# A change to a kernel

A Trainium2 kernel in Tile. Each change is traced through the code before it is run; then its result is given, and at the end why.

## The inputs

From the reference program:

~~~python
D_MODEL = 1024
BATCH = 1
SEQ = 1024
DEPTH = 1
N_META = 16
CHUNK = 128
PAD = CHUNK - N_META
CONF_WIDTH = D_MODEL
CONF_KERNEL = 31
SSM_INNER = 2 * D_MODEL
SSM_HEAD_DIM = 64
SSM_HEADS = SSM_INNER // SSM_HEAD_DIM
SSM_GROUPS = 4
SSM_STATE = 128
SSM_CONV = 7
XBC_WIDTH = SSM_INNER + 2 * SSM_GROUPS * SSM_STATE
N_BRANCHES = 2
N_EXPERTS = 16
CAPACITY_FACTOR = 2
EXPERT_FF = 2 * D_MODEL
OFF_CONF = 0
OFF_Z = OFF_CONF + 2 * CONF_WIDTH
OFF_XBC = OFF_Z + SSM_INNER
OFF_DT = OFF_XBC + XBC_WIDTH
OFF_GATE = OFF_DT + 2 * SSM_HEADS
IN_WIDTH = OFF_GATE + N_BRANCHES * D_MODEL
EPS = 1e-6
kernel_name = "hybrid_conformer_ssd_ecmoe_encoder"
_drawn_inputs = setup_inputs
def setup_inputs(seed: int = 0) -> dict:
    key = jax.random.key(seed)
    ks = jax.random.split(key, 24)
    f32 = jnp.float32
    nrm = lambda k, shape, scale: jax.random.normal(k, shape, f32) * scale
    gain = lambda k, shape: 1.0 + 0.02 * jax.random.normal(k, shape, f32)
    L = DEPTH
    dt0 = jnp.exp(jax.random.uniform(ks[10], (L, 2, SSM_HEADS), f32, np.log(1e-3), np.log(1e-1)))
    dt_bias = dt0 + jnp.log(-jnp.expm1(-dt0))
    a_log = jnp.log(jax.random.uniform(ks[11], (L, 2, SSM_HEADS), f32, 1.0, 16.0))
    return {
        "x": jax.random.normal(ks[0], (BATCH, SEQ, D_MODEL), f32),
        "meta_tokens": nrm(ks[1], (N_META, D_MODEL), 1.0),
        "w_norm_mix": gain(ks[2], (L, D_MODEL)),
        "w_in": nrm(ks[3], (L, D_MODEL, IN_WIDTH), D_MODEL ** -0.5),
        "w_conf_dw": nrm(ks[4], (L, CONF_KERNEL, CONF_WIDTH), CONF_KERNEL ** -0.5),
        "b_conf_dw": nrm(ks[5], (L, CONF_WIDTH), 0.02),
        "conf_ln_g": gain(ks[6], (L, CONF_WIDTH)),
        "conf_ln_b": nrm(ks[7], (L, CONF_WIDTH), 0.02),
        "w_conf_out": nrm(ks[8], (L, CONF_WIDTH, D_MODEL), CONF_WIDTH ** -0.5),
        "w_ssm_conv": nrm(ks[9], (L, SSM_CONV, XBC_WIDTH), SSM_CONV ** -0.5),
        "b_ssm_conv": nrm(ks[12], (L, XBC_WIDTH), 0.02),
        "ssm_dt_bias": dt_bias,
        "ssm_a_log": a_log,
        "ssm_d": gain(ks[13], (L, SSM_HEADS)),
        "w_ssm_norm": gain(ks[14], (L, SSM_INNER)),
        "w_ssm_out": nrm(ks[15], (L, SSM_INNER, D_MODEL), SSM_INNER ** -0.5),
        "w_out": nrm(ks[16], (L, D_MODEL, D_MODEL), D_MODEL ** -0.5),
        "w_norm_ffn": gain(ks[17], (L, D_MODEL)),
        "w_router": nrm(ks[18], (L, D_MODEL, N_EXPERTS), D_MODEL ** -0.5),
        "w_exp_gate": nrm(ks[19], (L, N_EXPERTS, D_MODEL, EXPERT_FF), D_MODEL ** -0.5),
        "w_exp_up": nrm(ks[20], (L, N_EXPERTS, D_MODEL, EXPERT_FF), D_MODEL ** -0.5),
        "w_exp_down": nrm(ks[21], (L, N_EXPERTS, EXPERT_FF, D_MODEL), EXPERT_FF ** -0.5),
        "w_norm_final": gain(ks[22], (D_MODEL,)),
    }
def setup_inputs(seed=0):
    import zlib
    import numpy as np
    out = dict(_drawn_inputs(seed))
    spreads = {}
    factors = {'w_norm_mix': 2.868,
     'b_conf_dw': 4.038,
     'conf_ln_g': 5.467,
     'conf_ln_b': 7.576,
     'b_ssm_conv': 3.067,
     'ssm_d': 124.592,
     'w_ssm_norm': 4.429,
     'w_norm_ffn': 4.205,
     'w_norm_final': 22.52}
    for name, (base, spread) in spreads.items():
        noise = np.random.default_rng([zlib.crc32(name.encode()), seed]).standard_normal(out[name].shape)
        drawn = base * np.exp(spread * noise) if base else spread * noise
        out[name] = __import__('jax').numpy.asarray(drawn.astype(out[name].dtype))
    for name, factor in factors.items():
        out[name] = (out[name] * factor).astype(out[name].dtype)
    return out
~~~

## The kernel

This version passes the check below.

~~~python
from contextlib import ExitStack
import concourse.bass as bass
import concourse.tile as tile
from concourse import mybir
from concourse._compat import with_exitstack
F32 = mybir.dt.float32
FR = mybir.dt.float32r
BF = mybir.dt.bfloat16
F16 = mybir.dt.float16
I32 = mybir.dt.int32
AF = mybir.ActivationFunctionType
OP = mybir.AluOpType
AX = mybir.AxisListType
PSUM = bass.MemoryType.PSUM
DRAM = bass.MemoryType.DRAM
P = 128
D = 1024
NMETA = 16
T = 1040
KD = 8
H = 32
GR = 4
HG = 8
NE = 16
CAP = 130
FF = 2048
EPS = 1e-6
TK = 31
TS = 7
TOK = [(0, 16)] + [(16 + 128 * i, 128) for i in range(8)]
NTT = len(TOK)
NCH = [(0, 348), (348, 346), (694, 346)]
OFF_Z, OFF_XBC, OFF_DT, OFF_GATE = 2048, 4096, 7168, 7232
@with_exitstack
def tile_block(ctx, tc, x, meta_tokens, w_norm_mix, w_in, w_conf_dw, b_conf_dw, conf_ln_g, conf_ln_b,
               w_conf_out, w_ssm_conv, b_ssm_conv, ssm_dt_bias, ssm_a_log, ssm_d, w_ssm_norm, w_ssm_out,
               w_out, w_norm_ffn, w_router, w_exp_gate, w_exp_up, w_exp_down, w_norm_final, out, dbg=None):
    nc = tc.nc
    pe, act, dve, pool = nc.tensor, nc.scalar, nc.vector, nc.gpsimd
    def dump(name, ap, dst=None):
        if dbg is not None and name in dbg:
            d = dbg[name]
            nc.sync.dma_start(d if dst is None else dst(d), ap)
    dram = ctx.enter_context(tc.tile_pool(name="dram", bufs=1, space=DRAM))
    xbc_d = dram.tile([24, P, T], F32, name="xbc_d")
    conf_d = dram.tile([KD, P, T], F32, name="conf_d")
    gate_d = dram.tile([16, P, T], F32, name="gate_d")
    yz_d = dram.tile([16, P, T], F32, name="yz_d")
    xk_d = dram.tile([NTT, P, 20 * P], F32, name="xk_d")
    cs_d = dram.tile([64, T], F32, name="cs_d")
    hn_d = dram.tile([T, 2, D], F16, name="hn_d")
    h2_d = dram.tile([T, D], F32, name="h2_d")
    consts = ctx.enter_context(tc.tile_pool(name="consts", bufs=1))
    ident = consts.tile([P, P], F32, name="ident")
    ones = consts.tile([P, P], F32, name="ones")
    tri = {k: consts.tile([P, P], F32, name=f"tri_{k}") for k in ("le", "ge", "gt", "lt")}
    pool.memset(ones, 1.0)
    def tri_mask(dst, base, sign):
        pool.affine_select(out=dst, in_=ones, compare_op=OP.is_ge, fill=0.0, base=base,
                           pattern=[[sign, P]], channel_multiplier=-sign)
    tri_mask(tri["le"], 0, 1)
    tri_mask(tri["ge"], 0, -1)
    tri_mask(tri["lt"], -1, 1)
    tri_mask(tri["gt"], -1, -1)
    dve.tensor_mul(ident, tri["le"], tri["ge"])
    eps = consts.tile([P, 1], F32, name="eps")
    dve.memset(eps, EPS)
    cp = consts.tile([P, KD, 36], F32, name="cp")
    sp = consts.tile([P, 24, 8], F32, name="sp")
    d2 = consts.tile([P, 16], F32, name="d2")
    dtb = consts.tile([64, 1], F32, name="dtb")
    aneg = consts.tile([64, 1], F32, name="aneg")
    dtw = consts.tile([P, NTT, 2, 64], F32, name="dtw")
    ncs = consts.tile([P, NTT, 64], F32, name="ncs")
    etot = consts.tile([P, NTT, 64], F32, name="etot")
    ssq = consts.tile([P, T], F32, name="ssq")
    nc.sync.dma_start(dtb, ssm_dt_bias[0].rearrange("d (h o) -> (d h) o", o=1))
    nc.sync.dma_start(aneg, ssm_a_log[0].rearrange("d (h o) -> (d h) o", o=1))
    act.activation(out=aneg, in_=aneg, func=AF.Exp)
    dve.tensor_scalar_mul(aneg, aneg, -1.0)
    pool.memset(ssq, 0.0)
    def mm3(ps, wh, wl, xh, xl, K):
        for k in range(K):
            pe.matmul(ps, wh(k), xh(k), start=(k == 0), stop=False)
            pe.matmul(ps, wh(k), xl(k), start=False, stop=False)
            pe.matmul(ps, wl(k), xh(k), start=False, stop=(k == K - 1))
    def rsqrt_mean(dst, src, n):
        act.activation(out=dst, in_=src, func=AF.Sqrt, scale=1.0 / n, bias=eps[:dst.shape[0]])
        dve.reciprocal(dst, dst)
    wstack = ctx.enter_context(ExitStack())
    wraw = wstack.enter_context(tc.tile_pool(name="wraw", bufs=3))
    wsp = wstack.enter_context(tc.tile_pool(name="wsp", bufs=2))
    mps = wstack.enter_context(tc.tile_pool(name="mps", bufs=3, space=PSUM))
    def load_w(w, col0, K, ncol=P):
        t = wraw.tile([P, KD, P], F32, name="wr")
        nc.sync.dma_start(t[:, :K, :ncol], w[:, col0:col0 + ncol].rearrange("(k p) c -> p k c", p=P))
        return t
    def split_w(raw, K=KD):
        wh = wsp.tile([P, KD, P], FR, name="wh")
        wl = wsp.tile([P, KD, P], FR, name="wl")
        r = raw[:, :K]
        act.activation(out=wh[:, :K], in_=r, func=AF.Copy)
        dve.tensor_sub(wl[:, :K], r, wh[:, :K].bitcast(F32))
        return wh, wl
    with tc.tile_pool(name="upool", bufs=1) as upool, tc.tile_pool(name="stage", bufs=2) as stage:
        def wtile(col0):
            return split_w(load_w(w_in[0], col0, KD))
        uh = upool.tile([P, KD, T], FR, name="uh")
        ul = upool.tile([P, KD, T], FR, name="ul")
        with tc.tile_pool(name="a_sb", bufs=2) as sb, tc.tile_pool(name="a_ps", bufs=4, space=PSUM) as aps:
            wmix = sb.tile([P, D], F32, name="wmix", bufs=1)
            nc.scalar.dma_start(wmix, w_norm_mix[0].partition_broadcast(P))
            xts = []
            for c, (t0, L) in enumerate(TOK):
                xt = sb.tile([P, D], F32, name="xt", bufs=4)
                eng = nc.scalar if c % 2 else nc.sync
                eng.dma_start(xt[:L], meta_tokens if c == 0 else x[0, t0 - 16:t0 - 16 + L])
                scr = sb.tile([P, D], F32, name="scr")
                ss = sb.tile([P, 1], F32, name="ss")
                act.activation(out=scr[:L], in_=xt[:L], func=AF.Square, accum_out=ss[:L])
                rsqrt_mean(ss[:L], ss[:L], D)
                dve.scalar_tensor_tensor(xt[:L], xt[:L], ss[:L], wmix[:L], op0=OP.mult, op1=OP.mult)
                for q in range(2):
                    ps = aps.tile([P, 4, P], F32, name="tp")
                    for j in range(4):
                        k = 4 * q + j
                        pe.transpose(ps[:, j, :L], xt[:L, k * P:(k + 1) * P], ident[:L, :L])
                    uu = uh[:, 4 * q:4 * q + 4, t0:t0 + L]
                    act.activation(out=uu, in_=ps[:, :, :L], func=AF.Copy)
                    dve.tensor_sub(ul[:, 4 * q:4 * q + 4, t0:t0 + L], ps[:, :, :L], uu.bitcast(F32))
            prow = sb.tile([36, D], F32, name="prow", bufs=1)
            nc.gpsimd.dma_start(prow[:TK], w_conf_dw[0])
            nc.gpsimd.dma_start(prow[31:32], b_conf_dw)
            nc.gpsimd.dma_start(prow[32:33], conf_ln_g)
            nc.gpsimd.dma_start(prow[33:34], conf_ln_b)
            nc.gpsimd.dma_start(prow[34:36], w_ssm_norm[0].rearrange("(r c) -> r c", r=2))
            srow = sb.tile([8, 3 * D], F32, name="srow", bufs=1)
            nc.gpsimd.dma_start(srow[:TS], w_ssm_conv[0])
            nc.gpsimd.dma_start(srow[7:8], b_ssm_conv)
            db = sb.tile([P, H], F32, name="db", bufs=1)
            nc.gpsimd.dma_start(db, ssm_d[0].partition_broadcast(P))
            for hh in range(2):
                dve.tensor_copy(d2[64 * hh:64 * hh + 64], db[64 * hh:64 * hh + 64, hh::2])
            ps = aps.tile([P, KD, 36], F32, name="tp")
            for j in range(KD):
                pe.transpose(ps[:, j], prow[:, j * P:(j + 1) * P], ident[:36, :36])
            dve.tensor_copy(cp, ps)
            ps = aps.tile([P, 24, 8], F32, name="tp")
            for j in range(24):
                pe.transpose(ps[:, j], srow[:, j * P:(j + 1) * P], ident[:8, :8])
            dve.tensor_copy(sp, ps)
        def proj(wsplit, t0, n):
            ps = mps.tile([P, 512], F32, name="mm")
            wh, wl = wsplit
            mm3(ps[:, :n], lambda k: wh[:, k, :], lambda k: wl[:, k, :],
                lambda k: uh[:, k, t0:t0 + n], lambda k: ul[:, k, t0:t0 + n], KD)
            return ps[:, :n]
        with tc.tile_pool(name="b1", bufs=2) as b1, tc.tile_pool(name="b1ps", bufs=2, space=PSUM) as b1ps:
            def do_dt():
                w = split_w(load_w(w_in[0], OFF_DT, KD))
                tt = [b1.tile([64, T], F32, name=f"dt{i}", bufs=1) for i in range(4)]
                v, e, s, s2 = tt
                for t0, n in NCH:
                    ps = proj(w, t0, n)
                    act.activation(out=v[:, t0:t0 + n], in_=ps[:64], func=AF.Identity, bias=dtb)
                act.activation(out=e, in_=v, func=AF.Abs)
                act.activation(out=e, in_=e, func=AF.Exp, scale=-1.0)
                dve.tensor_scalar_add(s, e, 2.0)
                dve.reciprocal(s, s)
                dve.tensor_mul(s, s, e)
                dve.tensor_mul(s2, s, s)
                dve.tensor_scalar(e, s2, 1.0 / 17, 1.0 / 15, op0=OP.mult, op1=OP.add)
                dve.tensor_mul(e, e, s2)
                for m in (13, 11, 9, 7, 5, 3):
                    dve.scalar_tensor_tensor(e, e, 1.0 / m, s2, op0=OP.add, op1=OP.mult)
                dve.scalar_tensor_tensor(e, e, 1.0, s, op0=OP.add, op1=OP.mult)
                dve.tensor_scalar_max(v, v, 0.0)
                dve.scalar_tensor_tensor(v, e, 2.0, v, op0=OP.mult, op1=OP.add)
                dump("dt", v)
                dve.tensor_scalar_mul(s, v, aneg)
                cst = b1.tile([P, NTT, 64], F32, name="cst", bufs=1)
                at = b1.tile([P, NTT, 64], F32, name="at", bufs=1)
                pool.memset(at[:, 0], 0.0)
                pool.memset(dtw[:, 0], 0.0)
                for c, (t0, L) in enumerate(TOK):
                    ps = b1ps.tile([P, 2, 64], F32, name="dtp")
                    pe.transpose(ps[:L, 0], v[:, t0:t0 + L], ident[:64, :64])
                    pe.transpose(ps[:L, 1], s[:, t0:t0 + L], ident[:64, :64])
                    act.activation(out=dtw[:L, c, 0], in_=ps[:L, 0], func=AF.Copy)
                    act.activation(out=at[:L, c], in_=ps[:L, 1], func=AF.Copy)
                def cums(lf, lb, fin):
                    for d, l in ((0, lf), (1, lb)):
                        ps = b1ps.tile([P, NTT, 32], F32, name="dtp")
                        pe.matmul(ps, l, at[:, :, 32 * d:32 * d + 32], start=True, stop=True)
                        fin(ps, slice(32 * d, 32 * d + 32))
                def fin_cs(ps, h):
                    act.activation(out=cst[:, :, h], in_=ps, func=AF.Copy)
                    dve.tensor_scalar_mul(ncs[:, :, h], ps, -1.0)
                def fin_dec(ps, h):
                    w_ = dtw[:, :, 1, h]
                    act.activation(out=w_, in_=ps, func=AF.Exp)
                    dve.tensor_mul(w_, w_, dtw[:, :, 0, h])
                def fin_tot(ps, h):
                    act.activation(out=etot[:, :, h], in_=ps, func=AF.Exp)
                cums(tri["le"], tri["ge"], fin_cs)
                cums(tri["gt"], tri["lt"], fin_dec)
                cums(ones, ones, fin_tot)
                for c, (t0, L) in enumerate(TOK):
                    ps = b1ps.tile([64, P], F32, name="dtp")
                    pe.transpose(ps[:, :L], cst[:L, c], ident[:L, :L])
                    act.activation(out=e[:, t0:t0 + L], in_=ps[:, :L], func=AF.Copy)
                nc.gpsimd.dma_start(cs_d, e)
            def do_xbc(j, w):
                pre = b1.tile([P, T + 6], F32, name="pre")
                pool.memset(pre[:, 0:3], 0.0)
                pool.memset(pre[:, T + 3:T + 6], 0.0)
                for t0, n in NCH:
                    ps = proj(w, t0, n)
                    act.activation(out=pre[:, 3 + t0:3 + t0 + n], in_=ps, func=AF.Copy)
                po = b1.tile([P, T], F32, name="po")
                act.activation(out=po, in_=pre[:, 0:T], func=AF.Identity, scale=sp[:, j, 0:1], bias=sp[:, j, 7:8])
                for m in range(1, TS):
                    dve.scalar_tensor_tensor(po, pre[:, m:m + T], sp[:, j, m:m + 1], po, op0=OP.mult, op1=OP.add)
                act.activation(out=po, in_=po, func=AF.Silu)
                nc.gpsimd.dma_start(xbc_d[j], po)
                if j < 20:
                    xt = b1.tile([P, NTT, P], F32, name="xt")
                    for c0 in (0, 1, 5):
                        cs = range(c0, min(c0 + 4, NTT)) if c0 else range(1)
                        ps = b1ps.tile([P, 4, P], F32, name="xtp")
                        for c in cs:
                            t0, L = TOK[c]
                            pe.transpose(ps[:L, c - c0], po[:, t0:t0 + L], ident)
                        L = TOK[c0][1]
                        act.activation(out=xt[:L, c0:c0 + len(cs)], in_=ps[:L, :len(cs)], func=AF.Copy)
                    cols = slice(j * P, j * P + P)
                    nc.gpsimd.dma_start(xk_d[0, :NMETA, cols], xt[:NMETA, 0])
                    nc.gpsimd.dma_start(xk_d[1:, :, cols].rearrange("c p n -> p c n"), xt[:, 1:])
            def do_conf(j, wa, wg):
                ci = b1.tile([P, T + 30], F32, name="ci")
                pool.memset(ci[:, 0:15], 0.0)
                pool.memset(ci[:, T + 15:T + 30], 0.0)
                for t0, n in NCH:
                    pg = proj(wg, t0, n)
                    sg = b1.tile([P, 348], F32, name="sg")
                    act.activation(out=sg[:, :n], in_=pg, func=AF.Sigmoid)
                    pa = proj(wa, t0, n)
                    dve.tensor_mul(ci[:, 15 + t0:15 + t0 + n], pa, sg[:, :n])
                co = b1.tile([P, T], F32, name="co")
                act.activation(out=co, in_=ci[:, 0:T], func=AF.Identity, scale=cp[:, j, 0:1], bias=cp[:, j, 31:32])
                for m in range(1, TK):
                    dve.scalar_tensor_tensor(co, ci[:, m:m + T], cp[:, j, m:m + 1], co, op0=OP.mult, op1=OP.add)
                nc.gpsimd.dma_start(conf_d[j], co)
            do_dt()
            for i in range(8):
                do_conf(i, wtile(i * P), wtile(D + i * P))
                for j in range(3 * i, 3 * i + 3):
                    do_xbc(j, wtile(OFF_XBC + j * P))
        dump("xbc", xbc_d)
        dump("conf", conf_d)
        with tc.tile_pool(name="s1", bufs=1) as s1, tc.tile_pool(name="s2", bufs=2) as s2, \
                tc.tile_pool(name="sps", bufs=1, space=PSUM) as sps:
            def gate_tile(j):
                w = wtile(OFF_GATE + j * P)
                st = stage.tile([P, T], F32, name="st")
                for t0, n in NCH:
                    ps = proj(w, t0, n)
                    act.activation(out=st[:, t0:t0 + n], in_=ps, func=AF.Sigmoid)
                nc.gpsimd.dma_start(gate_d[j], st)
            def z_tile(j, y):
                w = wtile(OFF_Z + j * P)
                st = stage.tile([P, T], F32, name="st")
                for t0, n in NCH:
                    ps = proj(w, t0, n)
                    act.activation(out=st[:, t0:t0 + n], in_=ps, func=AF.Silu)
                dve.tensor_mul(st, st, y)
                nc.gpsimd.dma_start(yz_d[j], st)
                sq = stage.tile([P, T], F32, name="sq", bufs=1)
                act.activation(out=sq, in_=st, func=AF.Square)
                pool.tensor_add(ssq, ssq, sq)
            fill = [(gate_tile, j, None) for j in range(16)]
            def filler():
                if fill:
                    f, j, y = fill.pop(0)
                    f(j) if y is None else f(j, y)
            def group(g):
                h0 = HG * g
                xs = [s1.tile([P, T], F32, name=f"xs{i}") for i in range(4)]
                Bt = s1.tile([P, T], F32, name="Bt")
                Ct = s1.tile([P, T], F32, name="Ct")
                for i in range(4):
                    nc.scalar.dma_start(xs[i], xbc_d[4 * g + i])
                nc.scalar.dma_start(Bt, xbc_d[16 + g])
                nc.scalar.dma_start(Ct, xbc_d[20 + g])
                Sb = s1.tile([P, 8, 512], F32, name="Sb")
                def bc(t, L):
                    return t[:L].unsqueeze(2).to_broadcast([L, HG, 64])
                def tok_major(c):
                    L = TOK[c][1]
                    xk = s2.tile([P, 512], F32, name="xk", bufs=3)
                    Bk = s2.tile([P, P], F32, name="Bk", bufs=3)
                    nc.scalar.dma_start(xk[:L], xk_d[c, :L, 512 * g:512 * g + 512])
                    nc.scalar.dma_start(Bk[:L], xk_d[c, :L, 2048 + P * g:2048 + P * g + P])
                    return xk, Bk
                def scaled(xk, c, d, w):
                    L = TOK[c][1]
                    o = s2.tile([P, 512], F32, name="xw", bufs=4)
                    pool.tensor_mul(o[:L].rearrange("p (h q) -> p h q", q=64),
                                    xk[:L].rearrange("p (h q) -> p h q", q=64),
                                    bc(dtw[:, c, w, 32 * d + h0:32 * d + h0 + HG], L))
                    return o
                def state(xB, c, d, prev, dst):
                    L = TOK[c][1]
                    xw = scaled(xB[0], c, d, 1)
                    ps = sps.tile([P, 512], F32, name="st_ps")
                    pe.matmul(ps, xB[1][:L], xw[:L], start=True, stop=True)
                    if prev is None:
                        act.activation(out=dst, in_=ps, func=AF.Copy)
                    else:
                        tmp = s2.tile([P, 512], F32, name="stmp", bufs=1)
                        pool.tensor_mul(tmp.rearrange("p (h q) -> p h q", q=64),
                                        prev.rearrange("p (h q) -> p h q", q=64),
                                        bc(etot[:, c, 32 * d + h0:32 * d + h0 + HG], P))
                        dve.tensor_add(dst, ps, tmp)
                for c in range(8, 0, -1):
                    xB = tok_major(c)
                    state(xB, c, 1, Sb[:, c] if c < 8 else None, Sb[:, c - 1])
                    if c % 2 == 0:
                        filler()
                Sf = None
                for c, (t0, L) in enumerate(TOK):
                    xB = tok_major(c)
                    rows, Es = [], []
                    for d in range(2):
                        row = s2.tile([P, HG, P], F32, name="row", bufs=3)
                        E = s2.tile([P, HG, P], F32, name="E")
                        nc.sync.dma_start(row[:, :, :L],
                                          cs_d[32 * d + h0:32 * d + h0 + HG, t0:t0 + L].partition_broadcast(P))
                        for j in range(HG):
                            hh = 32 * d + h0 + j
                            dve.tensor_scalar(E[:L, j, :L], row[:L, j, :L], ncs[:L, c, hh:hh + 1], 0.0,
                                              op0=OP.add, op1=OP.min)
                        act.activation(out=E[:L, :, :L], in_=E[:L, :, :L], func=AF.Exp)
                        if c != 8 * d:
                            act.activation(out=row[:, :, :L], in_=row[:, :, :L], func=AF.Exp)
                            dve.tensor_mul(row[:, :, :L], row[:, :, :L],
                                           Ct[:, t0:t0 + L].unsqueeze(1).to_broadcast([P, HG, L]))
                        rows.append(row)
                        Es.append(E)
                    ps = sps.tile([P, P], F32, name="cb")
                    pe.matmul(ps[:L, :L], Bt[:, t0:t0 + L], Ct[:, t0:t0 + L], start=True, stop=True)
                    cbm = s2.tile([P, 2, P], F32, name="cbm")
                    dve.tensor_mul(cbm[:L, 0, :L], ps[:L, :L], tri["le"][:L, :L])
                    dve.tensor_mul(cbm[:L, 1, :L], ps[:L, :L], tri["ge"][:L, :L])
                    for d in range(2):
                        Ed = Es[d][:L, :, :L]
                        dve.tensor_mul(Ed, Ed, cbm[:L, d, :L].unsqueeze(1).to_broadcast([L, HG, L]))
                    xd = [scaled(xB[0], c, 0, 0), scaled(xB[0], c, 1, 0)]
                    py = sps.tile([P, 4, P], F32, name="py", bufs=2)
                    for i in range(4):
                        terms = []
                        for d in range(2):
                            terms.append((xd[d], Es[d], L))
                        if c > 0:
                            terms.append((Sf, rows[0], P))
                        if c < 8:
                            terms.append((Sb[:, c], rows[1], P))
                        for q, (lt, rt, K) in enumerate(terms):
                            for hh in range(2):
                                j = 2 * i + hh
                                pe.matmul(py[64 * hh:64 * hh + 64, i, :L], lt[:K, 64 * j:64 * j + 64],
                                          rt[:K, j, :L], start=(q == 0), stop=(q == len(terms) - 1),
                                          skip_group_check=True)
                    for i in range(4):
                        xx = xs[i][:, t0:t0 + L]
                        dve.scalar_tensor_tensor(xx, xx, d2[:, 4 * g + i:4 * g + i + 1], py[:, i, :L],
                                                 op0=OP.mult, op1=OP.add)
                    if c < 8:
                        Sn = s2.tile([P, 512], F32, name="Sf")
                        state(xB, c, 0, Sf, Sn)
                        Sf = Sn
                    filler()
                return xs
            for g in range(GR):
                ys = group(g)
                for i in range(4):
                    dump(f"y{4 * g + i}", ys[i])
                while fill and g < GR - 1 and len(fill) > 8 * (GR - 1 - g):
                    filler()
                for i in range(4):
                    z_tile(4 * g + i, ys[i])
            while fill:
                filler()
        dump("gate", gate_d)
        dump("yz", yz_d)
    right = ctx.enter_context(ExitStack())
    accp = right.enter_context(tc.tile_pool(name="accp", bufs=1, side="right"))
    acc = accp.tile([P, KD, T], F32, name="acc")
    with tc.tile_pool(name="cpool", bufs=1) as cpool, tc.tile_pool(name="lnps", bufs=1, space=PSUM) as lnps:
        rs = cpool.tile([P, T], F32, name="rs")
        mean = cpool.tile([P, T], F32, name="mean")
        cc = cpool.tile([P, KD, T], F32, name="cc")
        def ones_sum(pss, src, first, last):
            for (t0, n), ps in zip(NCH, pss):
                pe.matmul(ps[:, :n], ones, src[:, t0:t0 + n], start=first, stop=last)
        def sums():
            return [lnps.tile([P, 512], F32, name=f"ln{i}") for i in range(3)]
        def conf_norm():
            for j in range(KD):
                nc.scalar.dma_start(cc[:, j], conf_d[j])
            pss = sums()
            for j in range(KD):
                ones_sum(pss, cc[:, j], j == 0, j == KD - 1)
            for (t0, n), ps in zip(NCH, pss):
                act.activation(out=mean[:, t0:t0 + n], in_=ps[:, :n], func=AF.Copy, scale=1.0 / D)
            pss = sums()
            for j in range(KD):
                dve.tensor_sub(cc[:, j], cc[:, j], mean)
                sq = cpool.tile([P, T], F32, name="lsq")
                act.activation(out=sq, in_=cc[:, j], func=AF.Square)
                ones_sum(pss, sq, j == 0, j == KD - 1)
            for (t0, n), ps in zip(NCH, pss):
                rsqrt_mean(mean[:, t0:t0 + n], ps[:, :n], D)
            for j in range(KD):
                dve.tensor_mul(cc[:, j], cc[:, j], mean)
                act.activation(out=cc[:, j], in_=cc[:, j], func=AF.Silu, scale=cp[:, j, 32:33], bias=cp[:, j, 33:34])
        with tc.tile_pool(name="yp", bufs=2) as yp:
            for g in range(GR):
                yh = yp.tile([P, 4, T], FR, name="yh")
                yl = yp.tile([P, 4, T], FR, name="yl", bufs=1)
                for i in range(4):
                    j = 4 * g + i
                    st = yp.tile([P, T], F32, name="yst")
                    nc.scalar.dma_start(st, yz_d[j])
                    w = cp[:, j % 8, 34 + j // 8:35 + j // 8]
                    act.activation(out=yh[:, i], in_=st, func=AF.Copy, scale=w)
                    dve.scalar_tensor_tensor(yl[:, i], st, w, yh[:, i].bitcast(F32), op0=OP.mult, op1=OP.subtract)
                for e in range(KD):
                    wh, wl = split_w(load_w(w_ssm_out[0, 512 * g:512 * g + 512], e * P, 4), 4)
                    for t0, n in NCH:
                        ps = mps.tile([P, 512], F32, name="mm")
                        mm3(ps[:, :n], lambda k: wh[:, k, :], lambda k: wl[:, k, :],
                            lambda k: yh[:, k, t0:t0 + n], lambda k: yl[:, k, t0:t0 + n], 4)
                        a_ = acc[:, e, t0:t0 + n]
                        if g == 0:
                            act.activation(out=a_, in_=ps[:, :n], func=AF.Copy)
                        else:
                            dve.tensor_add(a_, ps[:, :n], a_)
                if g == 0:
                    pss = sums()
                    ones_sum(pss, ssq, True, True)
                    for (t0, n), ps in zip(NCH, pss):
                        rsqrt_mean(rs[:, t0:t0 + n], ps[:, :n], 2 * D)
                    conf_norm()
        with tc.tile_pool(name="chl", bufs=1) as chl, tc.tile_pool(name="gst", bufs=2) as gst:
            ch = chl.tile([P, KD, T], FR, name="ch")
            cl = chl.tile([P, KD, T], FR, name="cl")
            for j in range(KD):
                act.activation(out=ch[:, j], in_=cc[:, j], func=AF.Copy)
                dve.tensor_sub(cl[:, j], cc[:, j], ch[:, j].bitcast(F32))
            for e in range(KD):
                gt = gst.tile([P, 2, T], F32, name="gt")
                nc.scalar.dma_start(gt[:, 0], gate_d[e])
                nc.scalar.dma_start(gt[:, 1], gate_d[8 + e])
                dve.tensor_mul(gt[:, 1], gt[:, 1], rs)
                dve.tensor_mul(acc[:, e], acc[:, e], gt[:, 1])
                wh, wl = split_w(load_w(w_conf_out[0], e * P, KD))
                for t0, n in NCH:
                    ps = mps.tile([P, 512], F32, name="mm")
                    mm3(ps[:, :n], lambda k: wh[:, k, :], lambda k: wl[:, k, :],
                        lambda k: ch[:, k, t0:t0 + n], lambda k: cl[:, k, t0:t0 + n], KD)
                    dve.tensor_mul(gt[:, 0, t0:t0 + n], ps[:, :n], gt[:, 0, t0:t0 + n])
                dve.tensor_add(acc[:, e], acc[:, e], gt[:, 0])
                dump("m", acc[:, e], dst=lambda d: d[e])
    wstack.close()
    rt = ctx.enter_context(tc.tile_pool(name="rt", bufs=1))
    aff = rt.tile([P, NTT, NE], F32, name="aff")
    aux = rt.tile([P, NTT, NE, 5], BF, name="aux")
    sx = rt.tile([P, 2], F32, name="sx")
    with tc.tile_pool(name="mhl", bufs=1) as mhl, tc.tile_pool(name="wo", bufs=1) as wop, \
            tc.tile_pool(name="eps_", bufs=2, space=PSUM) as eps_:
        mh = mhl.tile([P, KD, T], FR, name="mh")
        ml = mhl.tile([P, KD, T], FR, name="ml")
        woh = wop.tile([P, KD, D], FR, name="woh")
        wol = wop.tile([P, KD, D], FR, name="wol")
        for k in range(KD):
            wr = wop.tile([P, D], F32, name="wor", bufs=3)
            nc.sync.dma_start(wr, w_out[0, k * P:k * P + P])
            act.activation(out=woh[:, k], in_=wr, func=AF.Copy)
            dve.tensor_sub(wol[:, k], wr, woh[:, k].bitcast(F32))
            act.activation(out=mh[:, k], in_=acc[:, k], func=AF.Copy)
            dve.tensor_sub(ml[:, k], acc[:, k], mh[:, k].bitcast(F32))
        right.close()
        with tc.tile_pool(name="et", bufs=2, side="right") as et:
            wffn = et.tile([P, D], F32, name="wffn", bufs=1)
            nc.scalar.dma_start(wffn, w_norm_ffn[0].partition_broadcast(P))
            wabs = et.tile([P, D], F32, name="wabs", bufs=1)
            act.activation(out=wabs, in_=wffn, func=AF.Abs)
            dve.tensor_reduce(out=sx[:, 0:1], in_=wabs, axis=AX.X, op=OP.max)
            dve.tensor_scalar(sx[:, 0:1], sx[:, 0:1], 32.0, 2.0 ** -110, op0=OP.mult, op1=OP.max)
            sxi = sx.bitcast(I32)
            dve.tensor_scalar(sxi[:, 0:1], sxi[:, 0:1], 23, 23, op0=OP.logical_shift_right, op1=OP.logical_shift_left)
            dve.tensor_scalar(sxi[:, 1:2], sxi[:, 0:1], -1.0, float(268 << 23), op0=OP.mult, op1=OP.add)
            dve.tensor_scalar(sxi[:, 0:1], sxi[:, 0:1], float(14 << 23), None, op0=OP.subtract)
            wr_ = et.tile([P, KD, NE], F32, name="wrt", bufs=1)
            nc.scalar.dma_start(wr_, w_router[0].rearrange("(k p) e -> p k e", p=P))
            for c, (t0, L) in enumerate(TOK):
                xt = et.tile([P, D], F32, name="xt")
                nc.scalar.dma_start(xt[:L], meta_tokens if c == 0 else x[0, t0 - 16:t0 - 16 + L])
                for q in range(2):
                    ps = eps_.tile([P, 512], F32, name="wps")
                    cols = slice(512 * q, 512 * q + 512)
                    mm3(ps, lambda k: mh[:, k, t0:t0 + P], lambda k: ml[:, k, t0:t0 + P],
                        lambda k: woh[:, k, cols], lambda k: wol[:, k, cols], KD)
                    dve.tensor_add(xt[:L, cols], ps[:L], xt[:L, cols])
                nc.gpsimd.dma_start(h2_d[t0:t0 + L], xt[:L])
                hn = et.tile([P, D], F32, name="hn")
                ss = et.tile([P, 1], F32, name="ss")
                act.activation(out=hn[:L], in_=xt[:L], func=AF.Square, accum_out=ss[:L])
                rsqrt_mean(ss[:L], ss[:L], D)
                dve.scalar_tensor_tensor(hn[:L], xt[:L], ss[:L], wffn[:L], op0=OP.mult, op1=OP.mult)
                hhl = et.tile([P, 2, D], F16, name="hhl")
                act.activation(out=hhl[:L, 0], in_=hn[:L], func=AF.Copy, scale=sx[:L, 1:2])
                dve.scalar_tensor_tensor(hhl[:L, 1], hn[:L], sx[:L, 1:2], hhl[:L, 0], op0=OP.mult, op1=OP.subtract)
                nc.gpsimd.dma_start(hn_d[t0:t0 + L], hhl[:L])
                dump("hn", hn[:L], dst=lambda d: d[t0:t0 + L])
                hnT = et.tile([P, KD, P], F32, name="hnT")
                for q in range(2):
                    ps = eps_.tile([P, 4, P], F32, name="tps")
                    for i in range(4):
                        k = 4 * q + i
                        pe.transpose(ps[:, i, :L], hn[:L, k * P:k * P + P], ident[:L, :L])
                    act.activation(out=hnT[:, 4 * q:4 * q + 4, :L], in_=ps[:, :, :L], func=AF.Copy)
                ps = eps_.tile([NE, P], F32, name="lps", bufs=1)
                for k in range(KD):
                    pe.matmul(ps[:, :L], wr_[:, k], hnT[:, k, :L], start=(k == 0), stop=(k == KD - 1))
                lg = et.tile([NE, P], F32, name="lg")
                act.activation(out=lg[:, :L], in_=ps[:, :L], func=AF.Copy)
                ps = eps_.tile([P, NE], F32, name="lgt", bufs=1)
                pe.transpose(ps[:L], lg[:, :L], ident[:NE, :NE])
                mx = et.tile([P, 2], F32, name="mx")
                dve.tensor_reduce(out=mx[:L, 0:1], in_=ps[:L], axis=AX.X, op=OP.max, negate=True)
                ex = et.tile([P, NE], F32, name="ex")
                act.activation(out=ex[:L], in_=ps[:L], func=AF.Exp, bias=mx[:L, 0:1], accum_out=mx[:L, 1:2])
                dve.reciprocal(mx[:L, 1:2], mx[:L, 1:2])
                dve.tensor_scalar_mul(aff[:L, c], ex[:L], mx[:L, 1:2])
                a_ = aux[:L, c]
                dve.tensor_copy(a_[:, :, 2], aff[:L, c])
                dve.tensor_sub(ex[:L], aff[:L, c], a_[:, :, 2])
                dve.tensor_copy(a_[:, :, 3], ex[:L])
                dve.tensor_sub(a_[:, :, 4], ex[:L], a_[:, :, 3])
                dump("aff", aff[:L, c], dst=lambda d: d[t0:t0 + L])
    dump("h1", h2_d)
    HC = CAP // 2
    with tc.tile_pool(name="ring", bufs=5) as ring, tc.tile_pool(name="split", bufs=3) as split, tc.tile_pool(name="mo", bufs=2) as mo, \
            tc.tile_pool(name="mps2", bufs=2, space=PSUM) as mps2:
        identh = rt.tile([P, P], F16, name="identh")
        dve.tensor_copy(identh, ident)
        onesb = rt.tile([P, P], BF, name="onesb")
        dve.tensor_copy(onesb, ones)
        iot = rt.tile([P, CAP], F32, name="iot")
        pool.iota(iot, pattern=[[1, CAP]], base=0, channel_multiplier=0, allow_small_or_imprecise_dtypes=True)
        prt = rt.tile([P, 1], F32, name="prt")
        pool.iota(prt, pattern=[[0, 1]], base=0, channel_multiplier=1, allow_small_or_imprecise_dtypes=True)
        for c, (t0, L) in enumerate(TOK):
            pool.memset(aux[:, c, :, 0], float(t0))
        dve.tensor_copy(aux[:, :, :, 1], prt.unsqueeze(1).to_broadcast([P, NTT, NE]))
        class Route:
            def __init__(self, e):
                self.e = e
                self.row = mo.tile([P, T], F32, name="row", bufs=1)
                self.cnt = mo.tile([P, NTT, 3], F32, name="cnt")
                self.oh = mo.tile([P, NTT, CAP], BF, name="oh", bufs=1)
            def spread(self):
                for cs in ((0, 1, 2, 3), (4, 5, 6, 7), (8,)):
                    ps = mps2.tile([P, 512], F32, name="rp")
                    b0 = TOK[cs[0]][0]
                    for c in cs:
                        t0, L = TOK[c]
                        pe.transpose(ps[:, t0 - b0:t0 - b0 + L],
                                     aff[:L, c, self.e:self.e + 1].to_broadcast([L, P]), ident[:L, :L])
                    n = t0 + L - b0
                    act.activation(out=self.row[:, b0:b0 + n], in_=ps[:, :n], func=AF.Copy)
            def rank(self, c):
                row, cnt = self.row, self.cnt
                t0, L = TOK[c]
                junk = mo.tile([P, T], BF, name="junk", bufs=1)
                a_ = aff[:L, c, self.e:self.e + 1]
                if c:
                    dve.tensor_scalar(junk[:L, :t0], row[:L, :t0], a_, None, op0=OP.is_ge, op1=OP.add,
                                      accum_out=cnt[:L, c, 0:1])
                dve.tensor_scalar(junk[:L, t0:], row[:L, t0:], a_, cnt[:L, c, 0:1] if c else None,
                                  op0=OP.is_gt, op1=OP.add, accum_out=cnt[:L, c, 1:2])
                dve.scalar_tensor_tensor(junk[:L, :L], row[:L, t0:t0 + L], a_, tri["gt"][:L, :L],
                                         op0=OP.is_equal, op1=OP.mult, accum_out=cnt[:L, c, 2:3])
                dve.tensor_scalar(self.oh[:L, c], iot[:L], cnt[:L, c, 1:2], cnt[:L, c, 2:3],
                                  op0=OP.subtract, op1=OP.is_equal)
            def gather(self):
                ps = mps2.tile([HC, 2, 5], F32, name="rp")
                for h in range(2):
                    for c, (t0, L) in enumerate(TOK):
                        pe.matmul(ps[:, h], self.oh[:L, c, HC * h:HC * h + HC], aux[:L, c, self.e],
                                  start=(c == 0), stop=(c == 8))
                sl = mo.tile([HC, 2, 5], F32, name="sl")
                act.activation(out=sl, in_=ps, func=AF.Copy)
                self.idx = [mo.tile([HC, 1], I32, name=f"idx{h}") for h in range(2)]
                self.wgt = mo.tile([HC, 2], F32, name="wgt")
                for h in range(2):
                    dve.tensor_add(self.idx[h], sl[:, h, 0:1], sl[:, h, 1:2])
                dve.tensor_add(self.wgt, sl[:, :, 2], sl[:, :, 3])
                dve.tensor_add(self.wgt, self.wgt, sl[:, :, 4])
                self.xgs = []
                for h in range(2):
                    xg = mo.tile([HC, 2, D], F16, name="xg")
                    nc.gpsimd.indirect_dma_start(out=xg.rearrange("p a d -> p (a d)"), out_offset=None,
                                                 in_=hn_d.rearrange("t a d -> t (a d)"),
                                                 in_offset=bass.IndirectOffsetOnAxis(ap=self.idx[h][:, :1], axis=0))
                    self.xgs.append(xg)
            def turn(self):
                self.xT = [mo.tile([P, KD, CAP], F16, name=f"xT{i}") for i in range(2)]
                for i in range(2):
                    for k0 in (0, 4):
                        ps = mps2.tile([P, 4, 2, HC + 1], F16, name="rp")
                        for k in range(k0, k0 + 4):
                            for h in range(2):
                                pe.transpose(ps[:, k - k0, h, :HC], self.xgs[h][:, i, k * P:k * P + P],
                                             identh[:HC, :HC])
                        act.activation(out=self.xT[i][:, k0:k0 + 4].rearrange("p k (h c) -> p k h c", h=2),
                                       in_=ps[:, :, :, :HC], func=AF.Copy)
            def pieces(self):
                return [[self.spread, lambda: self.rank(0), lambda: self.rank(1)],
                        [lambda: self.rank(2), lambda: self.rank(3)],
                        [lambda: self.rank(4), lambda: self.rank(5)],
                        [lambda: self.rank(6), lambda: self.rank(7)],
                        [lambda: self.rank(8), self.gather], [], [self.turn], []]
        def scales(q):
            sq = mo.tile([P, 2], BF, name="sqb")
            dve.tensor_copy(sq, q)
            ps = mps2.tile([P, 2], F32, name="sps", bufs=1)
            pe.matmul(ps, onesb, sq, start=True, stop=True)
            sc = mo.tile([P, 3, 2], F32, name="sc", bufs=4)
            sci = sc.bitcast(I32)
            dve.tensor_scalar_max(sc[:, 0], ps, 1e-36)
            dve.tensor_scalar(sci[:, 0], sci[:, 0], 24, 23, op0=OP.logical_shift_right, op1=OP.logical_shift_left)
            dve.tensor_scalar(sci[:, 1], sci[:, 0], -1.0, float(204 << 23), op0=OP.mult, op1=OP.add)
            dve.tensor_scalar(sci[:, 2], sci[:, 0], float(50 << 23), None, op0=OP.add)
            dve.tensor_scalar_mul(sc[:, 2], sc[:, 2], sx[:, 0:1])
            return sc
        def gate_up(e, q, xT, ac):
            t = ring.tile([P, 2, KD, 256], F32, name="wst")
            wh = split.tile([P, 2, KD, 256], F16, name="wh")
            wl = split.tile([P, 2, KD, 256], F16, name="wl")
            sq = mo.tile([P, 2], F32, name="sq")
            for i, w in enumerate((w_exp_gate, w_exp_up)):
                nc.sync.dma_start(t[:, i], w[0, e, :, 256 * q:256 * q + 256].rearrange("(k p) f -> p k f", p=P))
                act.activation(out=wl[:, i].bitcast(BF), in_=t[:, i], func=AF.Square, accum_out=sq[:, i:i + 1])
            sc = scales(sq)
            for i in range(2):
                pool.tensor_scalar(wh[:, i], t[:, i], sc[:, 1, i:i + 1], 1.0, op0=OP.mult, op1=OP.mult)
                dve.scalar_tensor_tensor(wl[:, i], t[:, i], sc[:, 1, i:i + 1], wh[:, i], op0=OP.mult,
                                         op1=OP.subtract)
            pss = []
            for i in range(2):
                ps = mps2.tile([P, 2, CAP], F32, name="gu", bufs=3)
                for f in range(2):
                    cols = slice(f * P, f * P + P)
                    mm3(ps[:, f], lambda k: wh[:, i, k, cols], lambda k: wl[:, i, k, cols],
                        lambda k: xT[0][:, k], lambda k: xT[1][:, k], KD)
                pss.append(ps)
            sil = mo.tile([P, 2, CAP], F32, name="sil")
            act.activation(out=sil, in_=pss[0], func=AF.Silu, scale=sc[:, 2, 0:1])
            dve.scalar_tensor_tensor(ac[:, 2 * q:2 * q + 2], pss[1], sc[:, 2, 1:2], sil, op0=OP.mult, op1=OP.mult)
        dn = {}
        def down(e, q, ac, r):
            if q == 0:
                dn["yo"] = mo.tile([HC, 2, D], F32, name="yo", bufs=1)
            yo = dn["yo"]
            if q % 2 == 0:
                dn["t"] = ring.tile([P, 16, 256], F32, name="wst")
                nc.sync.dma_start(dn["t"], w_exp_down[0, e, :, P * q:P * q + 256].rearrange("(k p) f -> p k f", p=P))
            t, c0 = dn["t"], q % 2 * P
            yT = mo.tile([P, CAP], F32, name="yT")
            ps = mps2.tile([P, CAP], F32, name="dn")
            for k in range(16):
                pe.matmul(ps, t[:, k, c0:c0 + P], ac[:, k], start=(k == 0), stop=(k == 15))
            act.activation(out=yT, in_=ps, func=AF.Copy)
            ps = mps2.tile([HC, 2, P], F32, name="dn")
            for h in range(2):
                pe.transpose(ps[:, h], yT[:, HC * h:HC * h + HC], ident)
            for h in range(2):
                dve.tensor_scalar_mul(yo[:, h, P * q:P * q + P], ps[:, h], r.wgt[:, h:h + 1])
            if q == 7:
                for h in range(2):
                    nc.gpsimd.indirect_dma_start(out=h2_d, in_=yo[:, h], in_offset=None, compute_op=OP.add,
                                                 out_offset=bass.IndirectOffsetOnAxis(ap=r.idx[h][:, :1], axis=0),
                                                 oob_is_err=True)
        cur, prev = Route(0), None
        for fs in cur.pieces():
            for f in fs:
                f()
        for e in range(NE + 1):
            nxt = Route(e + 1) if e + 1 < NE else None
            ac = mo.tile([P, 16, CAP], F32, name="ac") if e < NE else None
            pieces = nxt.pieces() if nxt else [[]] * 8
            for q in range(8):
                if e < NE:
                    gate_up(e, q, cur.xT, ac)
                if prev:
                    down(e - 1, q, *prev)
                for f in pieces[q]:
                    f()
            prev, cur = (ac, cur), nxt
    with tc.tile_pool(name="fin", bufs=3) as fin:
        wfin = fin.tile([P, D], F32, name="wfin", bufs=1)
        nc.scalar.dma_start(wfin, w_norm_final.partition_broadcast(P))
        for c in range(1, NTT):
            t0, L = TOK[c]
            ht = fin.tile([P, D], F32, name="ht")
            (nc.sync if c % 2 else nc.scalar).dma_start(ht, h2_d[t0:t0 + L])
            scr = fin.tile([P, D], F32, name="fscr")
            ss = fin.tile([P, 1], F32, name="fss")
            act.activation(out=scr, in_=ht, func=AF.Square, accum_out=ss)
            rsqrt_mean(ss, ss, D)
            dve.scalar_tensor_tensor(scr, ht, ss, wfin, op0=OP.mult, op1=OP.mult)
            (nc.sync if c % 2 else nc.scalar).dma_start(out[0, t0 - 16:t0 - 16 + L], scr)
_INS = ['x', 'meta_tokens', 'w_norm_mix', 'w_in', 'w_conf_dw', 'b_conf_dw', 'conf_ln_g', 'conf_ln_b', 'w_conf_out',
        'w_ssm_conv', 'b_ssm_conv', 'ssm_dt_bias', 'ssm_a_log', 'ssm_d', 'w_ssm_norm', 'w_ssm_out', 'w_out',
        'w_norm_ffn', 'w_router', 'w_exp_gate', 'w_exp_up', 'w_exp_down', 'w_norm_final']
_OUTS = [((1, 1024, 1024), 'float32')]
def kernel(**inputs):
    import numpy as _np
    import concourse.bacc as _bacc
    import concourse.tile as _tile
    from concourse import mybir as _mybir
    from concourse.bass_utils import run_bass_kernel_spmd as _run
    nc = _bacc.Bacc("TRN2", target_bir_lowering=False, num_devices=1)
    arrays, args = {}, []
    for name in _INS:
        a = _np.ascontiguousarray(inputs[name])
        arrays[f"in_{name}_dram"] = a
        args.append(nc.dram_tensor(f"in_{name}_dram", a.shape, _mybir.dt.from_np(a.dtype), kind="ExternalInput").ap())
    for i, (shape, dtype) in enumerate(_OUTS):
        dt = _mybir.dt.from_np(_np.dtype(dtype))
        args.append(nc.dram_tensor(f"out_{i}_dram", shape, dt, kind="ExternalOutput").ap())
    with _tile.TileContext(nc, schedule_with_timeline_sim=True) as tc:
        tile_block(tc, *args)
    r = _run(nc, [arrays], core_ids=[0])
    got = tuple(r.results[0][f"out_{i}_dram"] for i in range(len(_OUTS)))
    return got[0]
~~~

## The check

Each version is built for the chip and then run in the instruction-level simulator with its race detector on. The run must end, and the outputs must be finite and agree with the reference within bounds. A version can fail by a data race, a semaphore race, a deadlock, NaN or inf, wrong values, a read of memory that it has not written, or a refusal by the build. The simulator fills memory that was never written with NaN and refuses most reads of bytes that still belong to an earlier tile. Tile gives a tile its slot at its first write; tiles of one tag take their slots in the order in which the code first writes them, while other ready work may be reordered; a deadlock over slots is found when the kernel is built.

## Change 1, to the kernel above

~~~diff
--- before.py
+++ after.py
@@ -568,10 +568,10 @@
         class Route:
             def __init__(self, e):
                 self.e = e
+            def spread(self):
                 self.row = mo.tile([P, T], F32, name="row", bufs=1)
                 self.cnt = mo.tile([P, NTT, 3], F32, name="cnt")
                 self.oh = mo.tile([P, NTT, CAP], BF, name="oh", bufs=1)
-            def spread(self):
                 for cs in ((0, 1, 2, 3), (4, 5, 6, 7), (8,)):
                     ps = mps2.tile([P, 512], F32, name="rp")
                     b0 = TOK[cs[0]][0]
@@ -603,8 +603,8 @@
                                   start=(c == 0), stop=(c == 8))
                 sl = mo.tile([HC, 2, 5], F32, name="sl")
                 act.activation(out=sl, in_=ps, func=AF.Copy)
-                self.idx = [mo.tile([HC, 1], I32, name=f"idx{h}") for h in range(2)]
-                self.wgt = mo.tile([HC, 2], F32, name="wgt")
+                self.idx = [mo.tile([HC, 1], I32, name=f"idx{h}", bufs=4) for h in range(2)]
+                self.wgt = mo.tile([HC, 2], F32, name="wgt", bufs=4)
                 for h in range(2):
                     dve.tensor_add(self.idx[h], sl[:, h, 0:1], sl[:, h, 1:2])
                 dve.tensor_add(self.wgt, sl[:, :, 2], sl[:, :, 3])
@@ -628,11 +628,8 @@
                         act.activation(out=self.xT[i][:, k0:k0 + 4].rearrange("p k (h c) -> p k h c", h=2),
                                        in_=ps[:, :, :, :HC], func=AF.Copy)
             def pieces(self):
-                return [[self.spread, lambda: self.rank(0), lambda: self.rank(1)],
-                        [lambda: self.rank(2), lambda: self.rank(3)],
-                        [lambda: self.rank(4), lambda: self.rank(5)],
-                        [lambda: self.rank(6), lambda: self.rank(7)],
-                        [lambda: self.rank(8), self.gather], [], [self.turn], []]
+                two = lambda c: [lambda: self.rank(c), lambda: self.rank(c + 1)]
+                return [[self.spread] + two(0), two(2), two(4), two(6), [lambda: self.rank(8), self.gather]]
         def scales(q):
             sq = mo.tile([P, 2], BF, name="sqb")
             dve.tensor_copy(sq, q)
@@ -694,22 +691,35 @@
                     nc.gpsimd.indirect_dma_start(out=h2_d, in_=yo[:, h], in_offset=None, compute_op=OP.add,
                                                  out_offset=bass.IndirectOffsetOnAxis(ap=r.idx[h][:, :1], axis=0),
                                                  oob_is_err=True)
-        cur, prev = Route(0), None
-        for fs in cur.pieces():
+        todo = {}
+        def plan(r, e, q):
+            for i, fs in enumerate(r.pieces()):
+                todo.setdefault((e + (q + i) // 8, (q + i) % 8), []).extend(fs)
+        routes = {0: Route(0)}
+        for fs in routes[0].pieces():
             for f in fs:
                 f()
+        routes[0].turn()
+        prev = None
         for e in range(NE + 1):
-            nxt = Route(e + 1) if e + 1 < NE else None
+            if e == 0:
+                routes[1] = Route(1)
+                plan(routes[1], 0, 0)
+                todo.setdefault((0, 7), []).append(routes[1].turn)
+            elif e + 1 < NE:
+                todo.setdefault((e, 3), []).append(routes[e + 1].turn)
+            if e + 2 < NE:
+                routes[e + 2] = Route(e + 2)
+                plan(routes[e + 2], e, 2 if e else 5)
             ac = mo.tile([P, 16, CAP], F32, name="ac") if e < NE else None
-            pieces = nxt.pieces() if nxt else [[]] * 8
             for q in range(8):
                 if e < NE:
-                    gate_up(e, q, cur.xT, ac)
+                    gate_up(e, q, routes[e].xT, ac)
                 if prev:
                     down(e - 1, q, *prev)
-                for f in pieces[q]:
+                for f in todo.get((e, q), ()):
                     f()
-            prev, cur = (ac, cur), nxt
+            prev = (ac, routes[e]) if e < NE else None
     with tc.tile_pool(name="fin", bufs=3) as fin:
         wfin = fin.tile([P, D], F32, name="wfin", bufs=1)
         nc.scalar.dma_start(wfin, w_norm_final.partition_broadcast(P))
~~~

### Trace

1. The diff, hunk by hunk.
 - Hunk 1: the `mo.tile` calls for `row` (bufs=1), `cnt` (2) and `oh` (1) move from `__init__` to `spread`.
 - Hunk 2: tags `idx0`, `idx1` and `wgt` go from 2 to 4 slots.
 - Hunk 3: `pieces` now has five entries and no `turn`.
 - Hunk 4: the loop uses a `todo` table keyed `(e, q)` and a `routes` dict; routing runs up to two experts ahead. Tags affected by timing: `row`, `cnt`, `oh`, `junk`, `sl`, `idx0`, `idx1`, `wgt`, `xg`, `xT0/xT1`, PSUM `rp`.

2. Hunk 1, names. `self.row`, `self.cnt`, `self.oh` are read in `rank` and `gather`. Does `spread` run before every `rank`? `pieces` begins `[self.spread] + two(0)`, so in the same list `spread` comes first. The slot is taken at the first write, so the later `tile()` call moves nothing else. `cnt` column 0 is read only under `if c`, after its own write. Closed.

3. Hunk 3, closures. `two = lambda c: [lambda: self.rank(c), lambda: self.rank(c + 1)]` binds `c` per call. So `two(0)`, `two(2)`, `two(4)`, `two(6)` give ranks 0 to 7, then rank 8 and `gather`. All nine `oh[:, c]` are written before `gather` reads them.

4. Hunk 4, the table by hand. Route 0 runs all pieces, then `routes[0].turn()`.
 - e=0: route 1 at (0,0) to (0,4), gather at (0,4); `turn` 1 at (0,7). Then `plan(routes[2], 0, 5)`: spread (0,5), ranks 2,3 at (0,6), ranks 4,5 at (0,7), ranks 6,7 at (1,0), rank 8 and gather at (1,1).
 - e=1: `turn` 2 at (1,3); `plan(routes[3], 1, 2)`: spread (1,2), gather (1,6).
 - e=7: `turn` 8 at (7,3); route 9 spread (7,2), gather (7,6).
 - e=13: route 15 spread (13,2), gather (13,6). e=14: `turn` 15 at (14,3), no new route. e=15 adds nothing. e=16: only `down(15, q)`; `routes[e].xT` sits under `if e < NE`, so `routes[16]` is never looked up.
 Is any key filled after its q has run? Entries for (e, ·) are added before that e's q loop or in an earlier e. No piece is lost.

5. Tags with one slot. Does route r+1 write `row` before route r's last read in program order? Route 1's rank 8 is at (0,4), route 2's spread at (0,5). Route 2's at (1,1), route 3's spread at (1,2). Route 9's at (7,6), route 10's spread at (8,2). Always later. `oh` is first written by rank 0 in the spread piece and last read by `gather`; same places, same order. `junk` is local to a rank. `cnt` has two slots and never needs more than one live route. No slot cycle here.

6. Tag `xg`, two slots, both taken by one route (h=0 and h=1). The next route's gather must come after the previous `turn`, or the build would find a cycle. Turn 0 is before the loop, gather 1 at (0,4). Turn 1 (0,7), gather 2 (1,1). Turn 2 (1,3), gather 3 (1,6). Turn 3 (2,3), gather 4 (2,6). Turn 14 (13,3), gather 15 (13,6). The order holds on every trip.
 Does a `turn` read `xg` before the gather has landed? `turn` r+1 follows its gather in code, so Tile tracks the read after write with a semaphore on the DMA; it need not rely on any queue order.

7. Tags `xT0` and `xT1`, two slots each. Turn 2 at (1,3) takes the slots of route 0, whose last read is `gate_up(0, 7)` at (0,7). Turn 3 at (2,3) takes route 1's, last read at (1,7). Turn 15 at (14,3) takes route 13's, last read (13,7). And `gate_up(1, 0)` reads route 1's `xT`, written at (0,7): within one q, `gate_up` precedes the todo list, so it is written before (1,0). Closed.

8. Tags `idx` and `wgt`: this is the riskiest, since routes now live longer. Route r is written at (r-2, 6) and last read by `down(r, 7)` in trip r+1.
 At (1,6) route 3 is written while routes 0, 1, 2 are live, route 0 until (1,7): four live tiles, four slots. At (2,6) route 4 reuses route 0's slot; its last read was at (1,7). At (7,6) route 9 reuses route 5's, last read `down(5,7)` at (6,7). At (13,6) route 15 reuses route 11's, last read (12,7). Would fewer slots have sufficed? With two, gather 3 would wait on a read written later in code; four covers it exactly. Does the scatter's own read of `idx` count? It passes `ap=r.idx[h][:, :1]`, so the tile's release waits for it. Closed by `bufs=4`.

9. Values handed to `down`. `prev = (ac, routes[e])` gives `down(e, q, ac, routes[e])` in trip e+1, so `r.wgt` and `r.idx` belong to the same expert as `ac`. `ac` keeps two slots: expert e's is written while e-1's is read, as its call order shows.

10. DRAM. Does an earlier gather touch data that the scatters change? `gather` reads `hn_d`, which is finished before this section; the scatters add into `h2_d`. These are different tensors. The Trainium skill warns that an accumulating DMA beside another access of the same bytes loses writes; the accumulating DMAs and their order, two per expert at `q == 7`, are unmoved, and no access of `h2_d` is added.

11. PSUM. Tags: `rp` 2, `sps` 1, `gu` 3, `dn` 2 make 8 banks, which the Trainium skill gives as the whole of a partition. Does overlapping two routes hold an `rp` tile open? Each `rp` tile is written and evacuated inside one call of `spread`, `gather` or `turn`; at (1,3) `turn` 2 ends before route 3's ranks. No tile straddles calls.

12. SBUF. Added: two slots on each of three tags of 4 to 8 bytes, about 192 bytes at 32-byte padding. The sum: consts 18528, rt 3136, ring 5·16384 = 81920, split 6·8192 = 49152, mo 53984 before, 54176 now; 206912 bytes of about 208 KiB. About 6 KB remains.

13. Operands. No instruction is new; dtypes and shapes are as before. Routing still reads only `aff`, `aux`, `iot`, `tri`, `ident`, none written after setup. Rank arithmetic is unchanged, so values are too.

14. Weighing. No fault was found. The riskiest access is the write of `idx`/`wgt` for route e+2 at (e,6), with e-1, e and e+1 live; `bufs=4` closes it, and the `xg` reuse is closed by turns at q=3 coming before gathers at q=6. The forecast is that it passes.

Verdict before the run: it passes the check (chance of passing: 93 in 100).

### Result

The version passed the check.

## Why change 1 passed

A near version deadlocked:

~~~text
DeadlockException: Deadlock detected!
Tile rp_15430 (needed by I-15431, InstMatmult from kernel.py::580) is waiting for a slot of tag 'rp' (without tag= or offset=, a tile's tag is its name) of pool 'mps2' (bufs=2); all of that tag's slots are held by rp_15418, rp_15424.
Tile row_14868 (needed by I-15423, InstActivation from kernel.py::583) is waiting for a slot of tag 'row' (without tag= or offset=, a tile's tag is its name) of pool 'mo' (bufs=1); all of that tag's slots are held by row_14865.
[cut]
~~~

From that version to this one:

~~~diff
--- before.py
+++ after.py
@@ -569,8 +569,8 @@
             def __init__(self, e):
                 self.e = e
+            def spread(self):
                 self.row = mo.tile([P, T], F32, name="row", bufs=1)
                 self.cnt = mo.tile([P, NTT, 3], F32, name="cnt")
                 self.oh = mo.tile([P, NTT, CAP], BF, name="oh", bufs=1)
-            def spread(self):
                 for cs in ((0, 1, 2, 3), (4, 5, 6, 7), (8,)):
                     ps = mps2.tile([P, 512], F32, name="rp")
@@ -695,5 +695,5 @@
         def plan(r, e, q):
             for i, fs in enumerate(r.pieces()):
-                todo.setdefault((e, q + i), []).extend(fs)
+                todo.setdefault((e + (q + i) // 8, (q + i) % 8), []).extend(fs)
         routes = {0: Route(0)}
         for fs in routes[0].pieces():
@@ -711,5 +711,5 @@
             if e + 2 < NE:
                 routes[e + 2] = Route(e + 2)
-                plan(routes[e + 2], e, 0 if e else 3)
+                plan(routes[e + 2], e, 2 if e else 5)
             ac = mo.tile([P, 16, CAP], F32, name="ac") if e < NE else None
             for q in range(8):
~~~

The place most likely to break was the single slot of `row` (`bufs=1`). Tile serves tiles of one tag in the order of their first writes, and a slot is freed only after the last use of its tile, here a read. So here, where ranks 0 and 1 share the piece of `spread` and `row` and `junk` have one slot each, the next route's `spread` must come, in code order, after the previous route's `rank(8)`.

`plan(routes[e + 2], e, 2 if e else 5)` keeps that. Route 1 ends with `rank(8)` and `gather` at (0,4), and route 2's `spread` is at (0,5). Starting at 5 needs two pieces past q=7, which `(e + (q + i) // 8, (q + i) % 8)` carries to (1,0) and (1,1). Route 3 therefore starts at (1,2).

The near version used `0 if e else 3`. Route 2's `spread` then stood at (0,3), ahead of route 1's `rank(8)` at (0,4), which still reads `row`. That `rank(8)` cannot be moved ahead of the wait: its `junk` tile (one slot) comes in code order after those of route 2's ranks 0 and 1 at (0,3), which read the new `row`. This link is read from the code, as the message is cut. The message shows this: row_14868 waits for the slot held by row_14865, and rp_15430 waits behind rp_15418 and rp_15424, likely two of that `spread`'s transposes whose copies into `row` cannot run.

The move of `tile()` calls into `spread` does not decide it, since a slot is given at first write. The rule comes from the check's statement on slots and from the message.

On a chip. No chip run of this version is shown, and a pass in the simulator leaves that open.

The trace in hindsight. Step 5 decided it: rank 8 at (0,4), spread at (0,5), on a tag with one slot.

False steps, none changing the verdict:
- Step 6, "or the build would find a cycle": too strong. A gather placed ahead of the previous `turn` would wait for it, but no tag is shown that would hold that `turn` back.
- Step 8, "Route r is written at (r-2, 6)": true only from route 3. Routes 0, 1 and 2 are gathered before the loop, at (0,4) and at (1,1).
- Step 13, "reads only `aff`, `aux`, `iot`, `tri`, `ident`": `turn` also reads `identh` and `gather` reads `hn_d`.

The SBUF sum recounts to 206912. The pass settles the slot questions; two slots for `idx` was not run.

To carry over. When a change runs stages of successive iterations further ahead in code order, list for each tag the next first write against the last read of the tile whose slot it needs, the single-slot tags first, including the start-up trip where the spacing differs.
